# A change to a kernel

A Trainium2 kernel in Tile. Each change is traced through the code before it is run; then its result is given, and at the end why.

## The inputs

From the reference program:

~~~python
D_MODEL = 1024
BATCH = 1
SEQ = 1024
DEPTH = 1
D_MIX = D_MODEL
ATTN_HEADS = 8
ATTN_KV_HEADS = 2
ATTN_HEAD_DIM = 64
ATTN_GROUP = ATTN_HEADS // ATTN_KV_HEADS
WINDOW = 128
BLOCK = 128
N_BUCKETS = 32
MAX_DISTANCE = 128
GDN_HEADS = 4
GDN_HEAD_DIM = 128
CONV_K = 5
CHUNK = 64
N_DIR = 2
D_FF = 4 * D_MODEL
EPS = 1e-6
ATTN_Q = ATTN_HEADS * ATTN_HEAD_DIM
ATTN_KV = ATTN_KV_HEADS * ATTN_HEAD_DIM
GDN_W = GDN_HEADS * GDN_HEAD_DIM
D_IN = ATTN_Q + 2 * ATTN_KV + 4 * GDN_W + 2 * N_DIR * GDN_HEADS
SPLIT_POINTS = (ATTN_Q,
                ATTN_Q + ATTN_KV,
                ATTN_Q + 2 * ATTN_KV,
                ATTN_Q + 2 * ATTN_KV + 3 * GDN_W,
                ATTN_Q + 2 * ATTN_KV + 4 * GDN_W,
                ATTN_Q + 2 * ATTN_KV + 4 * GDN_W + N_DIR * GDN_HEADS)
kernel_name = "hymba_swa_gdn_relu2_encoder"
_drawn_inputs = setup_inputs
def setup_inputs(seed: int = 0) -> dict:
    key = jax.random.key(seed)
    ks = jax.random.split(key, 16)
    nrm = lambda k, shape, scale: jax.random.normal(k, shape, dtype=jnp.float32) * scale
    gain = lambda k, shape: 1.0 + 0.02 * jax.random.normal(k, shape, dtype=jnp.float32)
    dt = jnp.exp(jax.random.uniform(ks[7], (DEPTH, N_DIR, GDN_HEADS), minval=math.log(1e-3), maxval=math.log(1e-1)))
    return {
        "x": nrm(ks[0], (BATCH, SEQ, D_MODEL), 1.0),
        "norm_mix_w": gain(ks[1], (DEPTH, D_MODEL)),
        "w_in": nrm(ks[2], (DEPTH, D_MODEL, D_IN), D_MODEL ** -0.5),
        "rel_bias": nrm(ks[3], (N_BUCKETS, ATTN_HEADS), 0.5),
        "attn_sink": nrm(ks[4], (DEPTH, ATTN_HEADS), 1.0),
        "conv_w": nrm(ks[5], (DEPTH, CONV_K, 3 * GDN_W), CONV_K ** -0.5),
        "gdn_a_log": jnp.log(jax.random.uniform(ks[6], (DEPTH, N_DIR, GDN_HEADS), minval=1.0, maxval=16.0)),
        "gdn_dt_bias": dt + jnp.log(-jnp.expm1(-dt)),
        "gdn_norm_w": gain(ks[8], (DEPTH, GDN_HEAD_DIM)),
        "w_out": nrm(ks[9], (DEPTH, D_MIX, D_MODEL), D_MIX ** -0.5),
        "norm_ffn_w": gain(ks[10], (DEPTH, D_MODEL)),
        "w_ffn_in": nrm(ks[11], (DEPTH, D_MODEL, D_FF), D_MODEL ** -0.5),
        "w_ffn_out": nrm(ks[12], (DEPTH, D_FF, D_MODEL), D_FF ** -0.5),
        "norm_final_w": gain(ks[13], (D_MODEL,)),
    }
def setup_inputs(seed=0):
    import zlib
    import numpy as np
    out = dict(_drawn_inputs(seed))
    spreads = {}
    factors = {'norm_mix_w': 3.943,
     'attn_sink': 64.0,
     'gdn_norm_w': 6.504,
     'norm_ffn_w': 11.493,
     'norm_final_w': 20.031,
     'rel_bias': 3.047}
    for name, (base, spread) in spreads.items():
        noise = np.random.default_rng([zlib.crc32(name.encode()), seed]).standard_normal(out[name].shape)
        drawn = base * np.exp(spread * noise) if base else spread * noise
        out[name] = __import__('jax').numpy.asarray(drawn.astype(out[name].dtype))
    for name, factor in factors.items():
        out[name] = (out[name] * factor).astype(out[name].dtype)
    return out
~~~

## The kernel

This version passes the check below. Parts that the changes do not touch are left out, as marked.

~~~python
import numpy as np
import concourse.bass as bass
import concourse.tile as tile
from concourse import mybir
from concourse.masks import make_identity
F32 = mybir.dt.float32
F32R = mybir.dt.float32r
BF16 = mybir.dt.bfloat16
AF = mybir.ActivationFunctionType
ALU = mybir.AluOpType
AX = mybir.AxisListType
P = 128
SEQ = 1024
D = 1024
NT = SEQ // P
NK = D // P
HALF = 512
GH = 4
DFF = 4096
EPS = 1e-6
WINDOW = 128
NBUCKETS = 32
MAXDIST = 128
NEG = -1e30
C_AQ, C_AK, C_AV = 0, 512, 640
C_GQ, C_GK, C_GV, C_Z, C_AB = 768, 1280, 1792, 2304, 2816
PG_BUFS = 29
def bucket_onehot():
# ... lines 29 to 40 left out
    return out
def weave(*streams):
    live = [[0.0, i, g, w] for i, (g, w) in enumerate(streams)]
    while live:
        s = min(live, key=lambda e: (e[0], e[1]))
        try:
            s[0] += next(s[2]) / s[3]
        except StopIteration:
            live.remove(s)
def run(gen):
    for _ in gen:
        pass
def chain(*gens):
    for g in gens:
        yield from g
class Block:
    def __init__(self, tc, io, dbg=None):
        self.tc, self.nc, self.io = tc, tc.nc, io
        self.dbg = dbg or (lambda name, ap: None)
        self.n = 0
    def name(self, tag):
        self.n += 1
        return f"{tag}_{self.n}"
    def buf(self, tag, bufs, shape, dt=F32):
        return self.pool.tile(list(shape), dt, name=self.name(tag), tag=tag, bufs=bufs)
    def pg(self, shape=(P, SEQ), dt=F32):
        return self.buf("pg", PG_BUFS, shape, dt)
    def sc(self, shape=(P, SEQ), dt=F32):
        return self.buf("sc", 4, shape, dt)
    def wr(self, shape=(P, 4, 256), dt=F32):
        return self.buf("wr", 4, shape, dt)
    def wh(self, shape=(P, SEQ), dt=F32R):
        return self.buf("wh", 3, shape, dt)
    def wl(self, shape=(P, SEQ), dt=F32R):
        return self.buf("wl", 3, shape, dt)
    def pt(self, shape=(P, HALF), dt=F32):
        return self.buf("pt", 10, shape, dt)
    def small(self, shape, bufs=4, tag="sm"):
        return self.buf(tag, bufs, shape)
    def ps(self, tag, shape=(P, HALF)):
        return self.psum.tile(list(shape), F32, name=self.name(tag), tag=tag, bufs=4)
    def split(self, raw, h, l):
        nc = self.nc
        nc.scalar.copy(out=h, in_=raw)
        nc.gpsimd.tensor_tensor(out=l, in0=raw, in1=h.bitcast(F32), op=ALU.subtract)
    def mm3(self, ps, wh, wl, xh, xl, first, last):
        nc = self.nc
        nc.tensor.matmul(ps, wh, xh, start=first, stop=False)
        nc.tensor.matmul(ps, wh, xl, start=False, stop=False)
        nc.tensor.matmul(ps, wl, xh, start=False, stop=last)
    def setup(self):
        nc, io, c = self.nc, self.io, self.const
        t = lambda name, shape, dt=F32: c.tile(list(shape), dt, name=name)
# ... lines 94 to 112 left out
    def setup2(self):
        nc, io, c = self.nc, self.io, self.const
        t = lambda name, shape, dt=F32: c.tile(list(shape), dt, name=name)
# ... lines 116 to 119 left out
        for d, (cm, step) in enumerate(((-1, 1), (1, -1))):
# ... lines 121 to 144 left out
    def rstd(self, ss, out):
        nc = self.nc
        nc.gpsimd.tensor_scalar(out=ss, in0=ss, scalar1=1.0 / D, scalar2=EPS, op0=ALU.mult, op1=ALU.add)
        nc.gpsimd.tensor_tensor(out=out, in0=ss, in1=self.nhalf_exp[:, :1], op=ALU.pow)
    def load_x(self, t):
        x = self.pg((P, D))
        self.nc.sync.dma_start(out=x, in_=self.io["x"][0, t * P:(t + 1) * P, :])
        return x
    def norm_rows(self, x, dst=None):
        nc = self.nc
        ss, rs = self.small((P, 1)), self.small((P, 1))
        xs = dst if dst is not None else x
        scr = self.pt((P, D), BF16)
        nc.scalar.activation(out=scr, in_=x, func=AF.Square, accum_out=ss)
        self.rstd(ss, rs)
        nc.vector.tensor_scalar(out=xs, in0=x, scalar1=rs, scalar2=None, op0=ALU.mult)
        return xs
    def transpose_split(self, rows, w, pstag):
        nc = self.nc
        out = []
        for k in range(NK):
            ps = self.ps(pstag)
            for i in range(4):
                nc.tensor.transpose(ps[:, i * P:(i + 1) * P], rows[i][:, k * P:(k + 1) * P], self.ident)
            t = self.pg((P, 2, HALF), F32R)
            nc.scalar.activation(out=t[:, 0], in_=ps, func=AF.Copy, scale=w[:, k:k + 1])
            nc.vector.scalar_tensor_tensor(out=t[:, 1], in0=ps, scalar=w[:, k:k + 1], in1=t[:, 0].bitcast(F32),
                                           op0=ALU.mult, op1=ALU.subtract)
            out.append(t)
        return out
    def load_w(self, srcs):
        raws = []
        for kh in range(2):
            raw = self.wr()
            for sl, ap in srcs(kh):
                self.nc.sync.dma_start(out=raw[:, :, sl], in_=ap)
            raws.append(raw)
        return raws
    def w_cols(self, w, c0, n):
        return lambda kh: [(slice(0, n), w[kh * 512:(kh + 1) * 512, c0:c0 + n].rearrange("(k p) c -> p k c", p=P))]
    def split_w(self, raws, view):
        h, l = self.wh((P, NK, P)), self.wl((P, NK, P))
        for kh in range(2):
            self.split(view(raws[kh]), h[:, 4 * kh:4 * kh + 4, :], l[:, 4 * kh:4 * kh + 4, :])
        return h, l
    def gemm(self, ws, xs, pstag):
        ps = self.ps(pstag)
        for k in range(NK):
            self.mm3(ps, ws[0][:, k, :], ws[1][:, k, :], xs[k][:, 0], xs[k][:, 1], k == 0, k == NK - 1)
        return ps
    def pair(self, raws, order=None):
        ws = []
        for half in range(2):
            for i in range(2):
                if half == 0:
                    ws.append(self.split_w(raws, lambda r: r[:, :, i * P:(i + 1) * P]))
                yield i, half, self.gemm(ws[i], self.xt[half], "psA")
    def load_ab(self):
        raw = self.wr((P, NK, 16))
        self.nc.sync.dma_start(out=raw, in_=self.io["w_in"][0, :, C_AB:C_AB + 16].rearrange("(k p) c -> p k c", p=P))
        return raw
# ... lines 206 to 231 left out
    def gates(self, ps):
        nc = self.nc
        c = self.const
        mk = lambda name: c.tile([P, NT, 8], F32, name=name)
        tmp = lambda: self.small((P, NT, 8), bufs=6, tag="gt")
        vt = nc.vector
        bc = lambda a: a.unsqueeze(1).to_broadcast([P, NT, 8])
        u, nb = tmp(), tmp()
        vt.tensor_tensor(out=u, in0=ps[:, :, 0:8], in1=bc(self.dtb), op=ALU.add)
# ... lines 241 to 261 left out
        vt.tensor_scalar(out=g, in0=g, scalar1=-1.0, scalar2=None, op0=ALU.mult)
        self.dbg("g", g)
        self.dbg("beta", self.beta)
        gps = self.ps("psB", (P, 2, NT, 8))
        for d in range(2):
            sl = slice(4 * d, 4 * d + 4)
            nc.tensor.matmul(gps[:, 0, :, sl], self.tri[d], g[:, :, sl], start=True, stop=True)
        nc.tensor.matmul(gps[:, 1], self.ones, g, start=True, stop=True)
        gc2 = self.small((P, 2, NT, 8), bufs=1, tag="gc2")
        self.ngc, self.egc, self.negc, self.egl, self.ew = (mk(n) for n in ("ngc", "egc", "negc", "egl", "ew"))
        for r in range(2):
# ... lines 273 to 281 left out
        self.g12 = c.tile([P, P], BF16, name="g12")
        self.g3 = c.tile([64, P], BF16, name="g3")
        rr = self.sc((P, 4, P))
        r1, b1 = rr[:, 0, :], rr[:, 1, :]
        nc.scalar.copy(out=self.g12, in_=tp)
# ... lines 287 to 290 left out
        b2h = c.tile([64, P], BF16, name="b2h")
        vt.tensor_copy(out=b2h, in_=r1[0:64, :])
        vt.tensor_copy(out=b2b, in_=b2h)
        vt.tensor_tensor(out=self.g3, in0=r1[0:64, :], in1=b2b, op=ALU.subtract)
        self.cc, self.w2 = mk("cc"), mk("w2")
        self.dbg("ngc", self.ngc)
        self.dbg("egl", self.egl)
    def conv_silu(self, ct, raw, out):
        nc = self.nc
        acc = self.sc((P, SEQ))
        w = self.conv[:, ct, :]
        nc.vector.tensor_scalar(out=acc, in0=raw[:, 2:2 + SEQ], scalar1=w[:, 2:3], scalar2=None, op0=ALU.mult)
        for j in (0, 1, 3, 4):
            nc.vector.scalar_tensor_tensor(out=acc, in0=raw[:, j:j + SEQ], scalar=w[:, j:j + 1], in1=acc,
                                           op0=ALU.mult, op1=ALU.add)
        nc.scalar.activation(out=out, in_=acc, func=AF.Silu)
    def proj_conv(self, c0, kind, raws=None):
        nc = self.nc
        for p in range(2):
            if raws is None:
                raws = self.load_w(self.w_cols(self.io["w_in"][0], c0 + 256 * p, 256))
            bufs = []
            for i, half, ps in self.pair(raws):
                if half == 0:
                    raw = self.sc((P, SEQ + 4))
                    nc.gpsimd.memset(raw[:, 0:2], 0.0)
                    nc.gpsimd.memset(raw[:, SEQ + 2:SEQ + 4], 0.0)
                    bufs.append(raw)
                raw = bufs[i]
                nc.scalar.copy(out=raw[:, 2 + half * HALF:2 + (half + 1) * HALF], in_=ps)
                yield
                if half == 1:
                    h = 2 * p + i
                    ct = {"q": 0, "k": 4, "v": 8}[kind] + h
                    out = self.sc() if kind == "v" else self.pg()
                    self.conv_silu(ct, raw, out)
                    getattr(self, "head_" + kind)(h, out)
            raws = None
    def transposed(self, src, half, tag="psB"):
        nc = self.nc
        ps = self.ps(tag, (P, 4, P))
        for i in range(4):
            o = half * HALF + i * P
            nc.tensor.transpose(ps[:, i, :], src[:, o:o + P], self.ident)
        return ps
    def sumsq(self, ps, dst):
        scr = self.small((P, P), bufs=2, tag="scr")
        for i in range(4):
            self.nc.scalar.activation(out=scr, in_=ps[:, i, :], func=AF.Square, accum_out=dst[:, i:i + 1])
    def head_k(self, h, out):
        nc = self.nc
        self.kT[h] = out
        for half in range(2):
            ps = self.transposed(out, half)
            self.sumsq(ps, self.ssk[:, h, 4 * half:4 * half + 4])
            kt = self.pt((P, 4, P))
            nc.vector.tensor_copy(out=kt, in_=ps)
            nc.sync.dma_start(out=self.kvd[4 * half:4 * half + 4, :, 0, h, :].rearrange("c t d -> t c d"), in_=kt)
# ... lines 349 to 356 left out
    def head_q(self, h, out):
        self.qT[h] = out
        for half in range(2):
            ps = self.transposed(out, half)
            self.sumsq(ps, self.ssq[:, h, 4 * half:4 * half + 4])
    def head_v(self, h, out):
        nc = self.nc
        for half in range(2):
            ps = self.transposed(out, half)
            v = self.pt((P, 4, P))
            sl = slice(4 * half, 4 * half + 4)
            nc.vector.tensor_tensor(out=v, in0=ps, in1=self.irk[:, h, sl].unsqueeze(2).to_broadcast([P, 4, P]), op=ALU.mult)
            nc.sync.dma_start(out=self.kvd[sl, :, 1, h, :].rearrange("c t d -> t c d"), in_=v)
    def proj_z(self):
        nc = self.nc
        for p in range(2):
            raws = self.load_w(self.w_cols(self.io["w_in"][0], C_Z + 256 * p, 256))
            for i, half, ps in self.pair(raws):
                z = self.pt()
                nc.scalar.activation(out=z, in_=ps, func=AF.Silu)
                nc.sync.dma_start(out=self.zd[2 * p + i, :, half * HALF:(half + 1) * HALF], in_=z)
                yield 5.2
    def proj_attn(self):
        nc = self.nc
        w = self.io["w_in"][0]
        raws = self.load_w(self.w_cols(w, C_AK, 256))
        lo, up = slice(0, 64), slice(64, 128)
        self.kh, self.kl = [self.pg(dt=F32R) for _ in range(2)], self.pg(dt=F32R)
        self.va = self.pg((P, NT, P))
        for i, half, ps in self.pair(raws):
            tok = slice(half * HALF, (half + 1) * HALF)
            t = self.pt()
            nc.vector.tensor_copy(out=t, in_=ps)
            if i == 0:
                swap = self.pt()
                nc.sync.dma_start(out=swap[up, :], in_=t[lo, :])
                nc.sync.dma_start(out=swap[lo, :], in_=t[up, :])
                for v, (r, o) in enumerate(((lo, up), (up, lo))):
                    nc.scalar.copy(out=self.kh[v][r, tok], in_=t[r, :])
                    nc.scalar.copy(out=self.kh[v][o, tok], in_=swap[o, :])
                    nc.gpsimd.tensor_tensor(out=self.kl[r, tok], in0=t[r, :], in1=self.kh[v][r, tok].bitcast(F32),
                                            op=ALU.subtract)
            else:
                pv = self.transposed(t, 0)
                nc.vector.tensor_copy(out=self.va[:, 4 * half:4 * half + 4, :], in_=pv)
            yield 5.2
        for p in range(2):
            def srcs(kh):
                rows = w[kh * 512:(kh + 1) * 512]
                return [(slice(kv * P, (kv + 1) * P),
                         rows[:, kv * 256 + p * P:kv * 256 + (p + 1) * P].rearrange("(k p) c -> p k c", p=P))
                        for kv in range(2)]
            raws = self.load_w(srcs)
            ws = []
            for half in range(2):
                for i in range(2):
                    if half == 0:
                        h, l = self.wh((P, NK, 2, 64)), self.wl((P, NK, 2, 64))
                        for kh in range(2):
                            rv = raws[kh].rearrange("p k (v c) -> p k v c", v=2)
                            ks = slice(4 * kh, 4 * kh + 4)
                            for v in range(2):
                                self.split(rv[:, :, v, i * 64:(i + 1) * 64], h[:, ks, v, :], l[:, ks, v, :])
                        ws.append([x.rearrange("p k v c -> p k (v c)") for x in (h, l)])
                    ps = self.gemm(ws[i], self.xt[half], "psA")
                    q = self.pt()
                    nc.vector.tensor_scalar(out=q, in0=ps, scalar1=0.125, scalar2=None, op0=ALU.mult)
                    nc.sync.dma_start(out=self.qad[:, :, 2 * p + i, half * HALF:(half + 1) * HALF].rearrange("v c t -> (v c) t"),
                                      in_=q)
                    yield 5.2
    def bias_rows(self):
        nc = self.nc
        rb = self.small((NBUCKETS + 1, 8), bufs=1, tag="rb")
        nc.gpsimd.memset(rb[NBUCKETS:NBUCKETS + 1, :], 1.0)
        nc.sync.dma_start(out=rb[0:NBUCKETS, :], in_=self.io["rel_bias"])
        oh = self.pt((NBUCKETS + 1, 512))
        nc.sync.dma_start(out=oh, in_=self.io["onehot"])
        ps = self.ps("psB")
        nc.tensor.matmul(ps[:8, :], rb, oh, start=True, stop=True)
        row = self.pt((8, 512))
        nc.vector.tensor_copy(out=row, in_=ps[:8, :])
        nc.sync.dma_start(out=self.biasd, in_=row.unsqueeze(1).to_broadcast([8, P, 512]))
    def bias_table(self):
        self.bias = []
        for b in range(4):
            t = self.pg((P, 2, 3 * P))
            src = bass.AP(tensor=self.biasd.tensor, offset=self.biasd.offset + 2 * b * P * 512 + P - 1,
                          ap=[[511, P], [P * 512, 2], [1, 3 * P]])
            self.nc.sync.dma_start(out=t, in_=src)
            self.bias.append(t)
    def attn_scores(self, n, kv, mx, q):
        nc = self.nc
        lo, hi = max(n - 1, 0), min(n + 2, NT)
        width, boff = (hi - lo) * P, (lo - (n - 1)) * P
        rows = slice(64 * kv, 64 * kv + 64)
        tiles = []
        for gp in range(2):
            s = self.wr((P, 2, 3 * P))
            for i in range(2):
                g = 2 * gp + i
                head = 4 * kv + g
                ps = self.ps("psA")
                keys = slice(lo * P, hi * P)
                nc.tensor.matmul(ps[:, :width], q[:, g, :], self.kh[kv][:, keys], start=True, stop=False)
                nc.tensor.matmul(ps[:, :width], q[rows, g, :], self.kl[rows, keys], start=False, stop=True)
                nc.vector.tensor_tensor_reduce(out=s[:, i, :width], in0=ps[:, :width],
                                               in1=self.bias[head // 2][:, head % 2, boff:boff + width],
                                               op0=ALU.add, op1=ALU.max, scale=1.0, scalar=-3e38,
                                               accum_out=mx[:, g:g + 1])
            tiles.append(s)
        nm, es, sm = (self.small((P, 4), tag="nm", bufs=8) for _ in range(3))
        ns = self.nsink[:, 4 * kv:4 * kv + 4]
        nc.vector.scalar_tensor_tensor(out=nm, in0=mx, scalar=-1.0, in1=ns, op0=ALU.mult, op1=ALU.min)
        nc.vector.tensor_tensor(out=es, in0=nm, in1=ns, op=ALU.subtract)
# ... lines 471 to 476 left out
        for g in range(4):
            s = tiles[g // 2][:, g % 2, :width]
            nc.vector.tensor_scalar(out=s, in0=s, scalar1=sm[:, g:g + 1], scalar2=None, op0=ALU.mult)
        return tiles, list(range(lo, hi))
    def attn_transpose(self, tiles, kbs):
        nc = self.nc
        out = []
        for j in range(len(kbs)):
            ps = self.ps("psA", (P, 4, P))
            for g in range(4):
                nc.tensor.transpose(ps[:, g, :], tiles[g // 2][:, g % 2, j * P:(j + 1) * P], self.ident)
            pt = self.pt((P, 4, P))
            nc.scalar.copy(out=pt, in_=ps)
            out.append(pt)
        return out
    def attn_value(self, n, pts, kbs):
        nc = self.nc
        ps = self.ps("psA")
        for j, kb in enumerate(kbs):
            for kv in range(2):
                nc.tensor.matmul(ps[64 * kv:64 * kv + 64, :], self.va[:, kb, 64 * kv:64 * kv + 64],
                                 pts[kv][j].rearrange("p g q -> p (g q)"), start=j == 0, stop=j == len(kbs) - 1)
        o = self.pt()
        nc.vector.tensor_copy(out=o, in_=ps)
        nc.sync.dma_start(out=self.mad[n], in_=o)
    def attention(self):
        prev = None
        mx = lambda: self.small((P, 4), tag="nm", bufs=8)
        def query(n, kv):
            nc = self.nc
            both = (self.wl if kv else self.wh)((P, 2, 4, P), F32)
            raw, q = both[:, 0], both[:, 1].bitcast(F32R)
            for r in (slice(0, 64), slice(64, 128)):
                nc.sync.dma_start(out=raw[r], in_=self.qad[kv, :, :, n * P:(n + 1) * P])
            o = slice(64 - 64 * kv, 128 - 64 * kv)
            nc.scalar.copy(out=q, in_=raw)
            nc.gpsimd.tensor_tensor(out=q[o], in0=raw[o], in1=q[o].bitcast(F32), op=ALU.subtract)
            return q
        for n in range(NT):
            t0, kbs = self.attn_scores(n, 0, mx(), query(n, 0))
            yield 1.3
            if prev:
                p1 = self.attn_transpose(*prev[1])
                yield 1.3
                self.attn_value(prev[0], [prev[2], p1], prev[1][1])
                yield 2.6
            t1, _ = self.attn_scores(n, 1, mx(), query(n, 1))
            yield 1.3
            p0 = self.attn_transpose(t0, kbs)
            yield 1.3
            prev = (n, (t1, kbs), p0)
        p1 = self.attn_transpose(*prev[1])
        yield 1.3
        self.attn_value(prev[0], [prev[2], p1], prev[1][1])
        yield 2.6
    def prep(self):
        nc = self.nc
        self.diag = [self.sc((P, 32, 32)) for _ in range(2)]
        for c in range(NT):
            sl = slice(c * P, (c + 1) * P)
            gg, kq = self.ps("psB", (P, GH, P)), self.ps("psB", (P, GH, P))
            for h in range(GH):
                nc.tensor.matmul(gg[:, h, :], self.kT[h][:, sl], self.kT[h][:, sl], start=True, stop=True)
            for h in range(GH):
                nc.tensor.matmul(kq[:, h, :], self.kT[h][:, sl], self.qT[h][:, sl], start=True, stop=True)
            for d in range(2):
                dec, at = self.pt((P, GH, P)), self.pt((P, GH, P))
                rows = self.ps("psB", (P, GH, P))
                for h in range(GH):
                    i = 8 * c + 4 * d + h
                    nc.tensor.matmul(rows[:, h, :], self.selb[:, i:i + 1].to_broadcast([P, P]), self.g12,
                                     start=True, stop=False)
                    nc.tensor.matmul(rows[:, h, :], self.selb[0:64, i:i + 1].to_broadcast([64, P]), self.g3,
                                     start=False, stop=False)
                    nc.tensor.matmul(rows[:, h, :], self.identb, self.maskb[d], start=False, stop=True)
                for h in range(GH):
                    i = 4 * d + h
                    nc.scalar.activation(out=dec[:, h, :], in_=rows[:, h, :], func=AF.Exp,
                                         bias=self.ngc[:, c, i:i + 1])
                for h in range(GH):
                    i = 4 * d + h
                    nc.vector.scalar_tensor_tensor(out=at[:, h, :], in0=dec[:, h, :],
                                                   scalar=self.cc[:, c, i:i + 1], in1=gg[:, h, :],
                                                   op0=ALU.mult, op1=ALU.mult)
                for q in range(4):
                    r = slice(32 * q, 32 * q + 32)
                    nc.scalar.copy(out=self.diag[d][r, :, 4 * c:4 * c + 4].rearrange("p i h -> p h i"),
                                   in_=at[r, :, r])
                nc.sync.dma_start(out=self.atd[c, :, d], in_=at)
                nc.vector.tensor_tensor(out=dec, in0=dec, in1=kq, op=ALU.mult)
                nc.sync.dma_start(out=self.pd[c, :, d], in_=dec)
                yield 1.5
    def eliminate(self, d):
        nc = self.nc
        m = self.sc((P, 32, 32))
        nc.vector.transpose(out=m.rearrange("p a b -> p (a b)"), in_=self.diag[d].rearrange("p a b -> p (a b)"))
        t = self.sc((P, 32, 32))
        tf = t.rearrange("p a b -> p (a b)")
        nc.gpsimd.memset(tf, 0.0)
        nc.gpsimd.memset(tf[:, 0:1024:33], 1.0)
        elim = self.pt((P, HALF))
        yield 1.1
        for k in (range(31) if d == 0 else range(31, 0, -1)):
            rr, xx = (slice(k + 1, 32), slice(0, k + 1)) if d == 0 else (slice(0, k), slice(k, 32))
            nr, nx = rr.stop - rr.start, xx.stop - xx.start
            tmp = elim[:, :nr * nx].rearrange("p (a b) -> p a b", a=nr)
            nc.vector.tensor_tensor(out=tmp, in0=m[:, rr, k:k + 1].to_broadcast([P, nr, nx]),
                                    in1=t[:, k:k + 1, xx].to_broadcast([P, nr, nx]), op=ALU.mult)
            nc.vector.tensor_tensor(out=t[:, rr, xx], in0=t[:, rr, xx], in1=tmp, op=ALU.subtract)
            yield 0.55
        self.tdiag[d] = t
    def invert(self, tt):
        nc = self.nc
        blk = lambda q: slice(32 * q, 32 * q + 32)
        ct, ctt = [], []
        for d in range(2):
            a, b = self.pg((P, 32, 32)), self.pg((P, 32, 32))
            nc.vector.transpose(out=b.rearrange("p a b -> p (a b)"), in_=self.tdiag[d].rearrange("p a b -> p (a b)"))
            nc.vector.transpose(out=a, in_=self.tdiag[d].rearrange("p i x -> p x i"))
            ct.append(a)
            ctt.append(b)
        pairs = (((0, 1), (2, 3)), ((1, 0), (3, 2)))
        sub = ((0, 1), (3, 2))
# ... lines 600 to 602 left out
        for i in range(4):
            ns = slice(8 * i, 8 * i + 8)
            at = []
            for d in range(2):
                a = self.pg((P, 2, GH, P))
                nc.sync.dma_start(out=a, in_=self.atd[2 * i:2 * i + 2, :, d].rearrange("c p h x -> p c h x"))
                at.append(flat(a))
                tt[d][i] = self.pg((P, 2, GH, P)) if d else (self.wl if i % 2 else self.wh)((P, 2, GH, P), F32)
                nc.gpsimd.memset(tt[d][i].rearrange("p c h x -> p (c h x)"), 0.0)
            t = [flat(tt[d][i]) for d in range(2)]
            for d in range(2):
                for q in range(4):
                    nc.scalar.copy(out=t[d][blk(q), :, blk(q)], in_=ctt[d][blk(q), :, ns].rearrange("p x n -> p n x"))
            px = self.ps("psB", (P, 8, 32))
            for n in range(8):
                for j in range(2):
                    for d in range(2):
                        s, e = pairs[d][j]
                        nc.tensor.matmul(px[blk(e), n, :], at[d][blk(s), n, blk(e)], ct[d][blk(s), :, 8 * i + n],
                                         start=True, stop=True)
            x32 = self.pg((P, 8, 32))
            nc.scalar.copy(out=x32, in_=px)
            yield 1.4
            pyt, py = self.ps("psB", (P, 8, 32)), self.ps("psB", (P, 8, 32))
            for n in range(8):
                for j in range(2):
                    for d in range(2):
                        s, e = pairs[d][j]
                        nc.tensor.matmul(pyt[blk(s), n, :], x32[blk(e), n, :], ctt[d][blk(e), :, 8 * i + n],
                                         start=True, stop=True)
                for d in range(2):
                    e = sub[d][1]
                    nc.tensor.matmul(py[blk(e), n, :], ctt[d][blk(e), :, 8 * i + n], x32[blk(e), n, :],
                                     start=True, stop=True)
            t64 = self.pg((P, 8, 64))
            for d in range(2):
                for s, e in pairs[d]:
                    nc.vector.tensor_scalar(out=t[d][blk(s), :, blk(e)], in0=pyt[blk(s)], scalar1=-1.0, scalar2=None,
                                            op0=ALU.mult)
                a, b = sub[d]
                for q in (a, b):
                    c = slice(32 * (q % 2), 32 * (q % 2) + 32)
                    nc.scalar.copy(out=t64[blk(q), :, c], in_=ct[d][blk(q), :, ns].rearrange("p x n -> p n x"))
                nc.gpsimd.memset(t64[blk(a), :, 32 * (b % 2):32 * (b % 2) + 32], 0.0)
                nc.vector.tensor_scalar(out=t64[blk(b), :, 32 * (a % 2):32 * (a % 2) + 32], in0=py[blk(b)], scalar1=-1.0,
                                        scalar2=None, op0=ALU.mult)
            yield 2.4
            px = self.ps("psB", (P, 8, 64))
            for d in range(2):
                s, e = ends[d]
                for n in range(8):
                    nc.tensor.matmul(px[e, n, :], at[d][s, n, e], t64[s, n, :], start=True, stop=True)
            xs = self.pg((P, 8, 64))
            nc.scalar.copy(out=xs, in_=px)
            yield 1.8
            py = self.ps("psB", (P, 8, 64))
            for d in range(2):
                s, e = ends[d]
                for n in range(8):
                    nc.tensor.matmul(py[s, n, :], xs[e, n, :], t[d][e, n, e], start=True, stop=True)
            for d in range(2):
                s, e = ends[d]
                nc.vector.tensor_scalar(out=t[d][s, :, e], in0=py[s], scalar1=-1.0, scalar2=None, op0=ALU.mult)
            yield 1.8
    def scan(self, d, tt):
        nc = self.nc
        order = range(NT) if d == 0 else range(NT - 1, -1, -1)
        state = None
        tag = "psB"
        for step, c in enumerate(order):
            sl = slice(c * P, (c + 1) * P)
            last = step == NT - 1
            ta, tb = self.sc((P, 2, GH, P)), self.sc((P, 2, GH, P))
            k, r = ta[:, 0], ta[:, 1]
            if last:
                nc.sync.dma_start(out=r, in_=self.kvd[c, :, 1])
            else:
                nc.sync.dma_start(out=ta, in_=self.kvd[c])
            pmat = self.pg((P, GH, P))
            nc.sync.dma_start(out=pmat, in_=self.pd[c, :, d])
            if state is not None:
                ps = self.ps(tag, (P, GH, P))
                for h in range(GH):
                    nc.tensor.matmul(ps[:, h, :], self.kT[h][:, sl], state[:, h, :], start=True, stop=True)
                for h in range(GH):
                    i = 4 * d + h
                    nc.vector.scalar_tensor_tensor(out=r[:, h, :], in0=ps[:, h, :], scalar=self.negc[:, c, i:i + 1],
                                                   in1=r[:, h, :], op0=ALU.mult, op1=ALU.add)
            px = self.ps(tag, (P, GH, P))
            for h in range(GH):
                nc.tensor.matmul(px[:, h, :], tt[c // 2][:, c % 2, h, :], r[:, h, :], start=True, stop=True)
            col = lambda a: a[:, c, 4 * d:4 * d + 4].unsqueeze(2).to_broadcast([P, GH, P])
            if not last:
                nc.vector.tensor_tensor(out=tb[:, 1], in0=px, in1=col(self.w2), op=ALU.mult)
            nc.vector.tensor_tensor(out=tb[:, 0], in0=px, in1=col(self.cc), op=ALU.mult)
            yield 2.2
            if not last:
                ps = self.ps(tag, (P, GH, P))
# ... lines 701 to 703 left out
                for h in range(GH):
                    i = 4 * d + h
                    if state is None:
                        nc.vector.tensor_copy(out=new[:, h, :], in_=ps[:, h, :])
                    else:
                        nc.vector.scalar_tensor_tensor(out=new[:, h, :], in0=state[:, h, :],
                                                       scalar=self.egl[:, c, i:i + 1], in1=ps[:, h, :],
                                                       op0=ALU.mult, op1=ALU.add)
            if d == 0 and c % 2 == 0:
                self.o[c // 2] = self.pg((P, 2, GH, P))
            o = self.o[c // 2][:, c % 2]
            po = self.ps(tag, (P, GH, P))
            for h in range(GH):
                nc.tensor.matmul(po[:, h, :], pmat[:, h, :], tb[:, 0, h, :], start=True, stop=True)
            if d == 0 and state is None:
                nc.vector.tensor_copy(out=o, in_=po)
            else:
                if state is not None:
                    pq = self.ps(tag, (P, GH, P))
                    for h in range(GH):
                        nc.tensor.matmul(pq[:, h, :], self.qT[h][:, sl], state[:, h, :], start=True, stop=True)
                    for h in range(GH):
                        i = 4 * d + h
                        if d == 0:
                            nc.scalar.activation(out=o[:, h, :], in_=pq[:, h, :], func=AF.Copy,
                                                 scale=self.egc[:, c, i:i + 1])
                        else:
                            nc.vector.scalar_tensor_tensor(out=o[:, h, :], in0=pq[:, h, :],
                                                           scalar=self.egc[:, c, i:i + 1], in1=o[:, h, :],
                                                           op0=ALU.mult, op1=ALU.add)
                nc.vector.tensor_tensor(out=o, in0=o, in1=po, op=ALU.add)
            if not last:
                state = new
            yield 2.6
    def load_wout(self, part):
        nc = self.nc
        w = self.io["w_out"][0]
        out = self.wo[part]
        for k in range(4 * part, 4 * part + 4):
            raw = self.wr((P, D))
            if k < 4:
                for kv in range(2):
                    r = (4 * kv + k) * 64
                    nc.sync.dma_start(out=raw[64 * kv:64 * kv + 64, :], in_=w[r:r + 64, :])
            else:
                nc.sync.dma_start(out=raw, in_=w[k * P:(k + 1) * P, :])
            h, l = (self.wh(), self.wl()) if k < 3 else (self.pg(dt=F32R), self.pg(dt=F32R))
            self.split(raw, h, l)
            out.append((h, l))
            yield 0.1
    def out_gemm(self, h, mh, ml, wo):
        nc = self.nc
        for nh in range(2):
            sl = slice(nh * HALF, (nh + 1) * HALF)
            ps = self.ps("psA")
            for k in range(4):
                self.mm3(ps, mh[:, k, :], ml[:, k, :], wo[k][0][:, sl], wo[k][1][:, sl], k == 0, k == 3)
            nc.vector.tensor_tensor(out=h[:, sl], in0=h[:, sl], in1=ps, op=ALU.add)
            yield 2.6
    def out_attn(self, order):
        while len(self.wo[0]) < 4:
            yield 0.5
        for c in order:
            mix = self.wr((P, 4, P))
            self.nc.sync.dma_start(out=mix, in_=self.mad[c].rearrange("p (g q) -> p g q", g=4))
            self.dbg(f"mixa{c}", mix)
            mh, ml = self.pt((P, 4, P), F32R), self.pt((P, 4, P), F32R)
            self.split(mix, mh, ml)
            self.h[c] = self.load_x(c)
            yield from self.out_gemm(self.h[c], mh, ml, self.wo[0])
    def out_gdn(self, c):
        nc = self.nc
        mix, zc = self.wr((P, GH, P)), self.wr((P, 2, GH, P))
        nc.sync.dma_start(out=zc[:, 0], in_=self.zd[:, :, c * P:(c + 1) * P].rearrange("h p t -> p h t"))
        o = self.o[c // 2][:, c % 2]
        so, f = self.small((P, GH)), self.small((P, GH))
        scr = self.small((P, P), bufs=2, tag="scr")
        for h in range(GH):
            nc.scalar.activation(out=scr, in_=o[:, h, :], func=AF.Square, accum_out=so[:, h:h + 1])
        s2 = self.sq2[:, :, c]
        nc.vector.tensor_tensor(out=so, in0=so, in1=s2, op=ALU.mult)
        nc.vector.tensor_scalar(out=so, in0=so, scalar1=1.0 / P, scalar2=EPS, op0=ALU.mult, op1=ALU.add)
        nc.vector.reciprocal(out=so, in_=so)
        nc.vector.tensor_tensor(out=so, in0=so, in1=s2, op=ALU.mult)
        nc.gpsimd.tensor_tensor(out=f, in0=so, in1=self.half_exp[:, 0:4], op=ALU.pow)
        nc.vector.tensor_tensor(out=zc[:, 1], in0=o, in1=f.unsqueeze(2).to_broadcast([P, GH, P]), op=ALU.mult)
        ps = self.ps("psB", (P, GH, P))
        for h in range(GH):
            nc.tensor.transpose(ps[:, h, :], zc[:, 1, h, :], self.ident)
        nc.vector.scalar_tensor_tensor(out=mix, in0=ps, scalar=self.w_gdn, in1=zc[:, 0], op0=ALU.mult, op1=ALU.mult)
        self.dbg(f"mixg{c}", mix)
        m = self.pg((P, 2, GH, P), F32R)
        self.split(mix, m[:, 0], m[:, 1])
        return m[:, 0], m[:, 1]
    def hn_half(self, half):
        rows = [self.norm_rows(self.h[4 * half + i], self.sc((P, D))) for i in range(4)]
        return self.transpose_split(rows, self.w_ffn, "psA")
    def load_w1(self, g):
        raws = self.load_w(self.w_cols(self.io["w_ffn_in"][0], 256 * g, 256))
        return [self.split_w(raws, lambda r: r[:, :, i * P:(i + 1) * P]) for i in range(2)]
    def load_w2(self, g):
        out = []
        for i in range(2):
            raw = self.wr((P, D))
            r = (2 * g + i) * P
            self.nc.sync.dma_start(out=raw, in_=self.io["w_ffn_out"][0, r:r + P, :])
            h, l = self.sc(dt=F32R), self.sc(dt=F32R)
            for half in range(2):
                sl = slice(half * HALF, (half + 1) * HALF)
                self.split(raw[:, sl], h[:, sl], l[:, sl])
            out.append((h, l))
        return out
    def ffn1(self, w1, first=False):
        nc = self.nc
        out = [[None, None], [None, None]]
        order = [(i, half) for half in (1, 0) for i in range(2)] if first else [(i, half) for i in range(2) for half in (1, 0)]
        for i, half in order:
            a = self.pg((P, 2, HALF), F32R)
            ps = self.gemm(w1[i], self.hnt[half], "psA")
            r, q = self.pt(), self.pt()
            nc.scalar.activation(out=r, in_=ps, func=AF.Relu)
            nc.vector.scalar_tensor_tensor(out=q, in0=ps, scalar=0.0, in1=r, op0=ALU.max, op1=ALU.mult)
            nc.scalar.copy(out=a[:, 0], in_=q)
            nc.gpsimd.tensor_tensor(out=a[:, 1], in0=q, in1=a[:, 0].bitcast(F32), op=ALU.subtract)
            out[i][half] = a
        return out
    def ffn2(self, a, w2, tiles, last):
        nc = self.nc
# ... lines 832 to 842 left out
    def finish(self, t):
        nc = self.nc
        ss, rs = self.small((P, 1)), self.small((P, 1))
        scr = self.pt((P, D), BF16)
        nc.scalar.activation(out=scr, in_=self.h[t], func=AF.Square, accum_out=ss)
        self.rstd(ss, rs)
        o = self.wr((P, D))
        nc.vector.scalar_tensor_tensor(out=o, in0=self.h[t], scalar=rs, in1=self.w_fin, op0=ALU.mult, op1=ALU.mult)
        nc.sync.dma_start(out=self.io["out"][0, t * P:(t + 1) * P, :], in_=o)
    def build(self):
        tc, nc = self.tc, self.nc
        with (
            tc.tile_pool(name="const", bufs=1) as self.const,
            tc.tile_pool(name="pool", bufs=1) as self.pool,
            tc.tile_pool(name="psum", bufs=1, space=bass.MemoryType.PSUM) as self.psum,
            tc.tile_pool(name="dram", bufs=1, space=bass.MemoryType.DRAM) as dram,
        ):
            d = lambda name, shape: dram.tile(list(shape), F32, name=name)
            self.biasd = d("biasd", (8, P, 512))[:]
            self.zd, self.mad = d("zd", (GH, P, SEQ))[:], d("mad", (NT, P, HALF))[:]
            self.qad = d("qad", (2, 64, 4, SEQ))[:]
            self.kvd = d("kvd", (NT, P, 2, GH, P))[:]
            self.pd, self.atd = d("pd", (NT, P, 2, GH, P))[:], d("atd", (NT, P, 2, GH, P))[:]
            self.phases()
    def phases(self):
        nc = self.nc
        w = self.io["w_in"][0]
        self.setup()
        xs = [self.load_x(t) for t in range(4)]
        raw_ab = self.load_ab()
        raw_k = self.load_w(self.w_cols(w, C_GK, 256))
        xs += [self.load_x(t) for t in range(4, NT)]
        self.setup2()
        self.kT, self.qT, self.o, self.h = ([None] * NT for _ in range(4))
        self.xt = []
        ab, k = self.proj_ab(raw_ab), self.proj_conv(C_GK, "k", raw_k)
        for half in range(2):
            rows = [self.norm_rows(xs[4 * half + i]) for i in range(4)]
            self.xt.append(self.transpose_split(rows, self.w_mix, "psA"))
            next(ab)
            if half == 0:
                next(k), next(k)
        run(ab)
        run(k)
        run(self.proj_conv(C_GV, "v"))
        run(self.proj_conv(C_GQ, "q"))
        self.sq2 = self.const.tile([P, GH, NT], F32, name="sq2")
        nc.vector.tensor_scalar(out=self.sq2, in0=self.ssq, scalar1=EPS, scalar2=float(P), op0=ALU.add, op1=ALU.mult)
        nc.vector.reciprocal(out=self.sq2, in_=self.sq2)
        self.tdiag = [None, None]
        self.bias_rows()
        weave((chain(self.proj_z(), self.proj_attn()), 104.0),
              (chain(self.prep(), self.eliminate(0), self.eliminate(1)), 75.0))
        self.bias_table()
        tt = [[None] * 4, [None] * 4]
        self.wo = [[], []]
        back = range(NT - 1, -1, -1)
        weave((chain(self.attention(), self.out_attn(back)), 117.0),
              (chain(self.invert(tt), self.scan(0, tt[0]), self.load_wout(0), self.scan(1, tt[1]), self.load_wout(1)), 95.0))
        self.hnt = [None, None]
        for c in back:
            mh, ml = self.out_gdn(c)
            run(self.out_gemm(self.h[c], mh, ml, self.wo[1]))
            self.dbg(f"h{c}", self.h[c])
            if c == 2:
                self.hnt[1] = self.hn_half(1)
                w1 = self.load_w1(0)
        self.hnt[0] = self.hn_half(0)
        ng = DFF // 256
        a = self.ffn1(w1, True)
        w1, w2 = self.load_w1(1), self.load_w2(0)
        for g in range(ng):
            if g + 1 < ng:
                nxt = self.ffn1(w1)
                if g + 2 < ng:
                    w1 = self.load_w1(g + 2)
                else:
                    self.w_fin = self.wh((P, D), F32)
                    nc.sync.dma_start(out=self.w_fin, in_=self.io["norm_final_w"].unsqueeze(0).to_broadcast([P, D]))
            self.ffn2(a, w2, (7, 6, 5, 4, 3, 2, 1, 0), g == ng - 1)
            if g + 1 < ng:
                a, w2 = nxt, self.load_w2(g + 1)
_INS = ["x", "norm_mix_w", "w_in", "rel_bias", "attn_sink", "conv_w", "gdn_a_log", "gdn_dt_bias", "gdn_norm_w", "w_out",
        "norm_ffn_w", "w_ffn_in", "w_ffn_out", "norm_final_w"]
def kernel(**inputs):
    import concourse.bacc as bacc
    from concourse.bass_utils import run_bass_kernel_spmd
    nc = bacc.Bacc("TRN2", target_bir_lowering=False, num_devices=1)
    arrays = {f"in_{n}": np.ascontiguousarray(inputs[n]) for n in _INS}
    arrays["in_onehot"] = bucket_onehot()
    io = {n[3:]: nc.dram_tensor(n, a.shape, mybir.dt.from_np(a.dtype), kind="ExternalInput").ap()
          for n, a in arrays.items()}
    io["out"] = nc.dram_tensor("out", (1, SEQ, D), F32, kind="ExternalOutput").ap()
    with tile.TileContext(nc, schedule_with_timeline_sim=True) as tc:
        Block(tc, io).build()
    r = run_bass_kernel_spmd(nc, [arrays], core_ids=[0])
    return r.results[0]["out"]
~~~

## The check

Each version is built for the chip and then run in the instruction-level simulator with its race detector on. The run must end, and the outputs must be finite and agree with the reference within bounds. A version can fail by a data race, a semaphore race, a deadlock, NaN or inf, wrong values, a read of memory that it has not written, or a refusal by the build. The simulator fills memory that was never written with NaN and refuses most reads of bytes that still belong to an earlier tile. Tile gives a tile its slot at its first write; tiles of one tag take their slots in the order in which the code first writes them, while other ready work may be reordered; a deadlock over slots is found when the kernel is built.

## Change 1, to the kernel above

~~~diff
--- before.py
+++ after.py
@@ -303,7 +303,9 @@
         for j in (0, 1, 3, 4):
             nc.vector.scalar_tensor_tensor(out=acc, in0=raw[:, j:j + SEQ], scalar=w[:, j:j + 1], in1=acc,
                                            op0=ALU.mult, op1=ALU.add)
+        out = acc if out is None else out
         nc.scalar.activation(out=out, in_=acc, func=AF.Silu)
+        return out
     def proj_conv(self, c0, kind, raws=None):
         nc = self.nc
         for p in range(2):
@@ -318,12 +320,12 @@
                     bufs.append(raw)
                 raw = bufs[i]
                 nc.scalar.copy(out=raw[:, 2 + half * HALF:2 + (half + 1) * HALF], in_=ps)
-                yield
+                yield 5.2
                 if half == 1:
                     h = 2 * p + i
                     ct = {"q": 0, "k": 4, "v": 8}[kind] + h
-                    out = self.sc() if kind == "v" else self.pg()
-                    self.conv_silu(ct, raw, out)
+                    out = None if kind == "v" else self.pg()
+                    out = self.conv_silu(ct, raw, out)
                     getattr(self, "head_" + kind)(h, out)
             raws = None
     def transposed(self, src, half, tag="psB"):
@@ -504,7 +506,7 @@
         mx = lambda: self.small((P, 4), tag="nm", bufs=8)
         def query(n, kv):
             nc = self.nc
-            both = (self.wl if kv else self.wh)((P, 2, 4, P), F32)
+            both = self.pg((P, 2, 4, P))
             raw, q = both[:, 0], both[:, 1].bitcast(F32R)
             for r in (slice(0, 64), slice(64, 128)):
                 nc.sync.dma_start(out=raw[r], in_=self.qad[kv, :, :, n * P:(n + 1) * P])
@@ -531,7 +533,7 @@
         yield 2.6
     def prep(self):
         nc = self.nc
-        self.diag = [self.sc((P, 32, 32)) for _ in range(2)]
+        self.diag = [self.pg((P, 32, 32)) for _ in range(2)]
         for c in range(NT):
             sl = slice(c * P, (c + 1) * P)
             gg, kq = self.ps("psB", (P, GH, P)), self.ps("psB", (P, GH, P))
@@ -620,7 +622,7 @@
                         s, e = pairs[d][j]
                         nc.tensor.matmul(px[blk(e), n, :], at[d][blk(s), n, blk(e)], ct[d][blk(s), :, 8 * i + n],
                                          start=True, stop=True)
-            x32 = self.pg((P, 8, 32))
+            x32 = self.pt((P, 8, 32))
             nc.scalar.copy(out=x32, in_=px)
             yield 1.4
             pyt, py = self.ps("psB", (P, 8, 32)), self.ps("psB", (P, 8, 32))
@@ -634,7 +636,7 @@
                     e = sub[d][1]
                     nc.tensor.matmul(py[blk(e), n, :], ctt[d][blk(e), :, 8 * i + n], x32[blk(e), n, :],
                                      start=True, stop=True)
-            t64 = self.pg((P, 8, 64))
+            t64 = self.pt((P, 8, 64))
             for d in range(2):
                 for s, e in pairs[d]:
                     nc.vector.tensor_scalar(out=t[d][blk(s), :, blk(e)], in0=pyt[blk(s)], scalar1=-1.0, scalar2=None,
@@ -652,7 +654,7 @@
                 s, e = ends[d]
                 for n in range(8):
                     nc.tensor.matmul(px[e, n, :], at[d][s, n, e], t64[s, n, :], start=True, stop=True)
-            xs = self.pg((P, 8, 64))
+            xs = self.pt((P, 8, 64))
             nc.scalar.copy(out=xs, in_=px)
             yield 1.8
             py = self.ps("psB", (P, 8, 64))
@@ -678,7 +680,7 @@
                 nc.sync.dma_start(out=r, in_=self.kvd[c, :, 1])
             else:
                 nc.sync.dma_start(out=ta, in_=self.kvd[c])
-            pmat = self.pg((P, GH, P))
+            pmat = self.pt((P, GH, P))
             nc.sync.dma_start(out=pmat, in_=self.pd[c, :, d])
             if state is not None:
                 ps = self.ps(tag, (P, GH, P))
@@ -760,10 +762,10 @@
                 self.mm3(ps, mh[:, k, :], ml[:, k, :], wo[k][0][:, sl], wo[k][1][:, sl], k == 0, k == 3)
             nc.vector.tensor_tensor(out=h[:, sl], in0=h[:, sl], in1=ps, op=ALU.add)
             yield 2.6
-    def out_attn(self, order):
+    def out_attn(self):
         while len(self.wo[0]) < 4:
             yield 0.5
-        for c in order:
+        for c in range(NT - 1, -1, -1):
             mix = self.wr((P, 4, P))
             self.nc.sync.dma_start(out=mix, in_=self.mad[c].rearrange("p (g q) -> p g q", g=4))
             self.dbg(f"mixa{c}", mix)
@@ -792,9 +794,19 @@
             nc.tensor.transpose(ps[:, h, :], zc[:, 1, h, :], self.ident)
         nc.vector.scalar_tensor_tensor(out=mix, in0=ps, scalar=self.w_gdn, in1=zc[:, 0], op0=ALU.mult, op1=ALU.mult)
         self.dbg(f"mixg{c}", mix)
-        m = self.pg((P, 2, GH, P), F32R)
-        self.split(mix, m[:, 0], m[:, 1])
-        return m[:, 0], m[:, 1]
+        mh, ml = self.pt((P, GH, P), F32R), self.pt((P, GH, P), F32R)
+        self.split(mix, mh, ml)
+        return mh, ml
+    def out_all(self):
+        while len(self.wo[1]) < 4:
+            yield 0.5
+        for c in range(NT - 1, -1, -1):
+            mh, ml = self.out_gdn(c)
+            yield from self.out_gemm(self.h[c], mh, ml, self.wo[1])
+            self.dbg(f"h{c}", self.h[c])
+            if c == 2:
+                self.hnt[1] = self.hn_half(1)
+                self.w1 = self.load_w1(0)
     def hn_half(self, half):
         rows = [self.norm_rows(self.h[4 * half + i], self.sc((P, D))) for i in range(4)]
         return self.transpose_split(rows, self.w_ffn, "psA")
@@ -884,29 +896,22 @@
                 next(k), next(k)
         run(ab)
         run(k)
-        run(self.proj_conv(C_GV, "v"))
         run(self.proj_conv(C_GQ, "q"))
         self.sq2 = self.const.tile([P, GH, NT], F32, name="sq2")
         nc.vector.tensor_scalar(out=self.sq2, in0=self.ssq, scalar1=EPS, scalar2=float(P), op0=ALU.add, op1=ALU.mult)
         nc.vector.reciprocal(out=self.sq2, in_=self.sq2)
         self.tdiag = [None, None]
         self.bias_rows()
-        weave((chain(self.proj_z(), self.proj_attn()), 104.0),
-              (chain(self.prep(), self.eliminate(0), self.eliminate(1)), 75.0))
+        weave((chain(self.proj_conv(C_GV, "v"), self.proj_z(), self.proj_attn()), 145.0),
+              (chain(self.prep(), self.eliminate(0), self.eliminate(1)), 110.0))
         self.bias_table()
         tt = [[None] * 4, [None] * 4]
         self.wo = [[], []]
-        back = range(NT - 1, -1, -1)
-        weave((chain(self.attention(), self.out_attn(back)), 117.0),
-              (chain(self.invert(tt), self.scan(0, tt[0]), self.load_wout(0), self.scan(1, tt[1]), self.load_wout(1)), 95.0))
         self.hnt = [None, None]
-        for c in back:
-            mh, ml = self.out_gdn(c)
-            run(self.out_gemm(self.h[c], mh, ml, self.wo[1]))
-            self.dbg(f"h{c}", self.h[c])
-            if c == 2:
-                self.hnt[1] = self.hn_half(1)
-                w1 = self.load_w1(0)
+        self.scanned = set()
+        weave((chain(self.attention(), self.out_attn(), self.out_all()), 150.0),
+              (chain(self.invert(tt), self.load_wout(0), self.scan(0, tt[0]), self.scan(1, tt[1]), self.load_wout(1)), 95.0))
+        w1 = self.w1
         self.hnt[0] = self.hn_half(0)
         ng = DFF // 256
         a = self.ffn1(w1, True)
~~~

### Trace

**Step 1. Hunks in order.**
- `conv_silu`: with `out=None` the result is `acc` in place, and it is returned. Tag `sc`.
- `proj_conv`: yields 5.2, and "v" passes None, so it uses one `sc` tile fewer per head.
- `query`: `both` moves from `wh`/`wl` to `pg`, 4 KiB.
- `prep`: `diag` moves from `sc` to `pg`, two tiles.
- `invert`: `x32`, `t64` and `xs` move from `pg` to `pt`.
- `scan`: `pmat` moves from `pg` to `pt`.
- `out_attn`: it loses its argument; the order is unchanged.
- `out_gdn`: the split goes to two `pt` tiles. New generator `out_all`; `self.w1`.
- `phases`: the v projection joins the first weave. In the second weave `load_wout(0)` runs before `scan(0)`, and `out_all` is chained in.

**Step 2. In-place Silu.** `nc.scalar.activation(out=out, in_=acc, func=AF.Silu)` with `out = acc` covers identical addresses element for element, on SBUF fp32. `head_v` then reads the returned tile. Its `self.irk` comes from the k phase, which `run(k)` finishes earlier. `prep` reads `kT` and `qT`, and both are complete before the weave. No fault here.

**Step 3. `sc` (4 slots) in the first weave.** Stream A adds 5.2/145 = 0.0359 per yield and prep adds 1.5/110 = 0.0136. Prep's 16 yields end at 0.218. A is then past its seventh yield (0.251), with `raw` 0 and 1 of p=1 live. `eliminate(0)` writes `m` and `t`, so four are live. The next `acc` needs a slot. Does that lock? `eliminate(0)` needs only `diag`, `m`, `t` and `elim`, whose `pt` write precedes `head_v`'s. It can run to its end, and `m` goes free. That is a stall and no cycle.

**Step 4. `pg` (29 slots) in the first weave.** `xt` 16, `kT` 4, `qT` 4, `diag` 2, `kh` 2, `kl` 1 and `va` 1 make 30. `proj_attn` starts at 83.2/145 = 0.574. `diag[0]` is last read by the transpose at the head of `eliminate(0)`, at 0.218, and `diag[1]`'s at 0.383. `va` can take a freed slot.

**Step 5. Shapes moved to `pt`.** (8,32) is 1 KiB, (8,64) is 2 KiB and (GH,P) is 2 KiB, while a `pt` slot is 512 × 4 = 2 KiB. The sizes fit.

**Step 6. `wh` and `wl` (3 slots each) after `invert`.** `tt[d][i] = ... (self.wl if i % 2 else self.wh)` for d=0 puts `tt[0][0]` and `tt[0][2]` in `wh`, and `tt[0][1]` and `tt[0][3]` in `wl`. Their last readers are in `scan(0)`: `tt[c // 2][:, c % 2, h, :]`. One slot of each tag is left.

`load_wout(0)` now precedes that scan: `h, l = (self.wh(), self.wl()) if k < 3`. k=0 takes the last slot of both and is held until `out_attn` ends. k=1 needs `tt[0][0]` freed for `h` (after chunk 1) and `tt[0][1]` freed for `l` (after chunk 3). k=2 needs later ones. By itself that is only a wait on scan(0). The question is what k=1 and k=2 hold meanwhile, and whether scan(0) needs it.

**Step 7. `wr` (4 slots) at that moment.** `invert` costs 4 × 7.4 = 29.6, and 29.6/95 = 0.3116. Attention costs 3.9 for n=0 and 7.8 per later n. At 45.5/150 = 0.3033 it has done `attn_transpose` of n=5's `t1`. Being lowest, it also does the value step, reaching 48.1/150 = 0.3207. Then `load_wout(0)` emits all four k up to 0.3158.

Live in `wr`: the two tiles of `t0` for n=6. Raw 0 loads, splits and goes free. Raw 1 and raw 2 load and stay, because their splits wait for `wh`/`wl`. That is four live. Raw 3 waits, and behind it in tag order come the two `s` tiles of `attn_scores(6, 1)`.

**Step 8. Can `t0` of n=6 be freed?** Its reader is `attn_transpose(t0, kbs)`, whose `psA` tiles come after the four `psA` tiles of `attn_scores(6, 1)`. `psA` has 4 bufs. Each score tile is evacuated only by `tensor_tensor_reduce(out=s[:, i, :width], ...)`, which writes the blocked `s`. So all four stay full, the transposes get no bank, and `t0` stays. Attention is stopped until raw 1 is split.

**Step 9. Can `scan(0)` advance to chunk 3 alone?** Step 0 is emitted at 0.3158, with its `pmat` before attention's blocked tiles. Its second part is due at 0.3389, and step 1 at 0.3389 + 2.6/95 = 0.3663. By then attention has emitted the `pt` tiles of n=6's `attn_transpose` (50.7/150 = 0.338) and more. Step 1's `pmat = self.pt((P, GH, P))` is first written after those in code order, so its load is held.

Step 1's `px` does not read `pmat`, so `tt[0][0]` may still be released, giving k=1 its `h`. But step 1's `po` does: `nc.tensor.matmul(po[:, h, :], pmat[:, h, :], ...)`. `po` is a `psB` tile, and step 2's `ps` and `px` come later in that tag, so they wait too. Chunks 2 and 3 never read `tt[0][1]`, and `wl` frees nothing. The tag of `new` is in left-out lines; whichever it is, this block stands.

**Step 10. The cycle.** Raw 1 needs `wl` from `tt[0][1]`, which needs scan chunk 3, which needs step 1's `pmat` in `pt`. That needs attention's earlier `pt` writes, then `psA`, then `s` in `wr`, then raw 1 released. Reordering ready work does not help, since every link is a slot or the first-write order within a tag. Formerly `scan(0)` was emitted before `load_wout(0)`, so `tt[0]` was freed without this wait, and `pmat` was in `pg`.

**Step 11. The rest.** `query` in `pg`: `kT`/`qT` 8, `kh`/`kl`/`va` 4, bias 4, `ct`/`ctt` 4, `tt[1]` 4 and `at` 2 make 26, plus queries, against 29; it can rotate. `out_all` waits on `len(self.wo[1]) < 4`, so both scans are emitted before `out_gdn` reads `self.o`. `self.w1` is set at c == 2, before its use. `self.scanned` is unused.

**Step 12. Forecast.** No value fault or unwritten read appeared. The slot cycle of steps 6 to 10 follows from fixed emission order and is met while the kernel is built. Deadlock is expected.

Verdict before the run: it deadlocks (chance of passing: 5 in 100).

### Result

The version deadlocked.

~~~text
DeadlockException: Deadlock detected!
Tile wr_677_4428 (needed by I-4429, InstDMACopy from kernel.py::749) is waiting for a slot of tag 'wr' of pool 'pool' (bufs=4); all of that tag's slots are held by wr_650_4323, wr_653_4332, wr_671_4414, wr_674_4421.
Tile wh_675_4424 (needed by I-4426, InstTensorCopy from kernel.py::84) is waiting for a slot of tag 'wh' of pool 'pool' (bufs=3); all of that tag's slots are held by wh_537_3709, wh_669_4410, wh_672_4417.
Tile wl_673_4418 (needed by I-4420, InstTensorTensor from kernel.py::85) is waiting for a slot of tag 'wl' of pool 'pool' (bufs=3); all of that tag's slots are held by wl_470_3354, wl_602_4054, wl_670_4411.
If the tiles on a line above must be live at the same time, raise bufs= for their tag or give some of them another tag.
  line 941, in kernel: with tile.TileContext(nc, schedule_with_timeline_sim=True) as tc:
~~~

## Trying a fix

Steps 6 to 10 found this. `wl_673_4418` is k=1's low half, blocked by `tt[0][1]` (`wl_470_3354`), `tt[0][3]` (`wl_602_4054`) and k=0's `wl_670_4411`. `wh_675_4424` is k=2's; `wr_677_4428` is raw 3, behind `t0` (650, 653) and raws 1 and 2 (671, 674). `scan(0)` must again precede `load_wout(0)`.

~~~diff
--- before.py
+++ after.py
@@ -911,5 +911,5 @@
         self.scanned = set()
         weave((chain(self.attention(), self.out_attn(), self.out_all()), 150.0),
-              (chain(self.invert(tt), self.load_wout(0), self.scan(0, tt[0]), self.scan(1, tt[1]), self.load_wout(1)), 95.0))
+              (chain(self.invert(tt), self.scan(0, tt[0]), self.load_wout(0), self.scan(1, tt[1]), self.load_wout(1)), 95.0))
         w1 = self.w1
         self.hnt[0] = self.hn_half(0)
~~~

Attention is emitted by 62.4/150 = 0.416, `scan(0)` by 68.0/95 = 0.716, so the loads meet neither score tiles in `wr` nor `tt[0]` in `wh`/`wl`. In `pt`, attention needs at most 7, beside two of `invert` or one `pmat`. In `pg`, `kT`/`qT` 8, `tt[1]` 4, `o` 4, `h` 8 and k=3's pair 2 make 26 of 29. The unseen tag of `new` and later `out_all` leave some risk; a pass is expected. Chance of passing: 86 in 100.

The patched version passed the check.

The pass confirms that the order of `load_wout(0)` and `scan(0)` was the fault, and the patch cures it; the patched version was not run on a chip. "`scan(0)` must again precede `load_wout(0)`" is too strong: k=0 fits the free `wh` and `wl` slots and k=3 uses `pg`, so only k=1 and k=2 need freed slots. The early load of `w_out` is given up. No hunk was tested alone.

## Why change 1 failed

Tile gives the slots of a tag in the order of first writes in the code. A load whose destination slots are freed only by a loop coded behind it must not meanwhile hold staging slots which that loop, even through a woven stream, depends on. Before the change, `scan(0)` came first, so `tt[0]` could be released without waiting for any tile of `load_wout(0)`.

On a chip. The build stops while the instructions are being ordered, so no program exists and nothing reaches a chip.

The trace in hindsight. The forecast before the run was right, and steps 6 and 7 decided it. No holder in the message contradicts them, and `tt[0][0]` was released as step 9 allowed. Step 8 is wrong that the four `psA` tiles stay full: the score matmuls of `attn_scores(6, 1)` read the tile of `query(6, 1)`, which is now in `pg` and is first written after k=3's `h, l` in that tag, so they do not run while raw 3 waits. The transposes of `t0` wait all the same, because their `psA` tiles come later in code order. Step 11 counted the `pg` slots for the queries and missed this order. The `pt` link of step 9 is not printed by the message, so it stays likely. Step 9 allowed for the left-out lines of `new` without guessing. It missed a shorter link: `self.o[c // 2] = self.pg(...)` is first written after k=3's `h, l` in `pg`, which wait for raw 3. The patched version removes both `pg` links: `scan(0)` is again coded first, and all of attention is coded before `load_wout(0)`.

To carry over. When a loader is moved ahead of the loop that frees its destination slots, count what its unsplit staging tiles hold meanwhile. Check whether that loop, or a woven stream it depends on, first writes a tile of the same tags later in code order.
